# A change to a kernel

A Trainium2 kernel in raw Bass. Each change is traced through the code before it is run; then its result is given, and at the end why.

## The inputs

From the reference program:

~~~python
D_MODEL = 1024
BATCH = 1
SEQ = 512
DEPTH = 1
MIX_DIM = D_MODEL
RWKV_HEADS = 8
RWKV_HEAD_DIM = 64
RWKV_DIM = RWKV_HEADS * RWKV_HEAD_DIM
LORA_W = 64
LORA_A = 64
LORA_G = 128
DIFF_HEADS = 4
DIFF_HEAD_DIM = 64
DIFF_DIM = DIFF_HEADS * 2 * DIFF_HEAD_DIM
RWKV_COLS = 3 * RWKV_DIM + LORA_W + LORA_A + LORA_G
DIFF_COLS = 3 * DIFF_DIM
IN_COLS = RWKV_COLS + DIFF_COLS
Q_BLOCK = 128
D_FF = 2816
CONV_WIDTH = 3
DECAY_SCALE = math.exp(-0.5)
RWKV_LN_EPS = 64e-5
NORM_EPS = 1e-6
SUBLN_EPS = 1e-5
NEG_INF = -1e30
D_CONV = D_MODEL // 2
D_POOL = D_MODEL // 2
D_SC = D_MODEL // 2
CONV_A_K = 31
SC_K = 3
POOL_WINDOWS = (2, 4, 8, 16)
N_POOL_GROUPS = len(POOL_WINDOWS)
POOL_GROUP_DIM = D_POOL // N_POOL_GROUPS
POOL_OUT_DIM = D_MODEL // N_POOL_GROUPS
MAX_WINDOW = max(POOL_WINDOWS)
N_BRANCH = 3
PROJ_SPLITS = (D_CONV, 2 * D_CONV, 2 * D_CONV + D_POOL, 2 * D_CONV + D_POOL + D_SC,
               2 * D_CONV + D_POOL + 2 * D_SC, 2 * D_CONV + D_POOL + 3 * D_SC)
def setup_inputs(seed=0):
    out = dict(first_inputs(seed))
    for name, value in second_inputs(seed + 1).items():
        if name != "x":
            out[name + "_2"] = value
    return out
def setup_inputs(seed=0):
    import zlib
    import numpy as np
    out = dict(_drawn_inputs(seed))
    spreads = {}
    factors = {'k_k': 6.963,
     'ln_x_b': 4.177,
     'lambda_q1': 5.401,
     'conv_b': 2.723,
     'norm_mix_g_2': 3.634,
     'conv_a_b_2': 21.926,
     'ln_a_g_2': 34.076,
     'ln_a_b_2': 30.727,
     'pool_scale_2': 7.391,
     'norm_x_g_2': 8.0,
     'norm_mem_g_2': 8.0,
     'norm_ffn_g_2': 4.288,
     'b_rg_2': 29.867,
     'b_re_2': 49.485,
     'norm_f_g_2': 7.901}
    for name, (base, spread) in spreads.items():
        noise = np.random.default_rng([zlib.crc32(name.encode()), seed]).standard_normal(out[name].shape)
        drawn = base * np.exp(spread * noise) if base else spread * noise
        out[name] = __import__('jax').numpy.asarray(drawn.astype(out[name].dtype))
    for name, factor in factors.items():
        out[name] = (out[name] * factor).astype(out[name].dtype)
    return out
~~~

## The kernel

This version passes the check below. Parts that the changes do not touch are left out, as marked.

~~~python
import math
from contextlib import ExitStack
import concourse.bass as bass
from concourse import mybir
F32 = mybir.dt.float32
F32R = mybir.dt.float32r
ALU = mybir.AluOpType
ACT = mybir.ActivationFunctionType
AX = mybir.AxisListType
P = 128
D = 1024
S = 512
# ... lines 13 to 67 left out
def build(nc, xT, memT, wstream, params, consts, lora, poolw, normf, out):
    with ExitStack() as ctx:
# ... lines 70 to 173 left out
        most = at("most", [2], ar + 57 * KB + 384)
# ... lines 175 to 223 left out
        names = ("lam_dot lora_act at_sc at_mx at_e at_p at_t at_te at_o at_sq at_ss at_sd at_done rk_up rk_upg "
# ... lines 225 to 230 left out
                 "f_toke f_mask f_count f_flag f_g f_idx f_tx f_xh f_xl f_silu f_hid f_ht f_hh f_hl f_y f_ye "
# ... lines 232 to 342 left out
        def _(pe):
# ... lines 344 to 662 left out
                    block_tiles(n + 1 + x, t + 4 + 2 * x, (n + 1 + x) % RING, (t + 4 + 2 * x) % 4)
                    pooled(4 * q + x)
            for b in range(4):
                n, t = B0["gate"] + 10 + b, T0["gate"] + 24 + 2 * b
                block_tiles(n, t, n % RING, t % 4)
                if b == 0:
                    pe.wait_ge(s["la_in"], 1)
                    mm(mb[:, 0, :], ones, sqa[:, :], start=True, stop=True).then_inc(s["la_mu"], 1)
                elif b == 1:
                    pe.wait_ge(s["la_sum"], 4)
                    for x in range(TT):
                        last = mm(mb[:, 1, x:x + 1], sqa[:, x * P:(x + 1) * P], ones[:, 0:1], start=True,
                                  stop=True)
                    last.then_inc(s["la_var"], 1)
                elif b == 2:
                    pe.wait_ge(s["la_rr"], 1)
                    for y in range(TT):
                        last = mm(mb[:, 1, y * P:(y + 1) * P], hn[:, y:y + 1].to_broadcast([P, P]), ident,
                                  start=True, stop=True)
                    last.then_inc(s["la_sp"], 1)
            for b in range(2):
                half_tiles(B0["gate"] + 14 + b, T0["gate"] + 32 + 4 * b, (AH, AL), None if b else s["ac_ready"])
            stage_blocks("o", 1, (s["mg_ready"], KT + 1))
            norm_sums(5, 2)
            stage_blocks("o", 1, None, start=1)
            norm_spread(5, 2)
            stage_blocks("o", 2, None, start=2)
            stage_blocks("kv", 4, (s["mem_ready"], 1), (MH, ML), ns=N_MEM)
            for b in range(4, 8):
                token_tiles(B0["kv"] + b, T0["kv"] + 2 * b, (MH, ML), ((0,), (1,)))
            norm(6)
            stage_blocks("q", 4, (xn_ready, 25))
            def x_scores(u):
                h, i = divmod(u, TT)
                pe.wait_ge(evac, T0["q"] + 8)
                if u >= 3:
                    pe.wait_ge(s["xs_e"], u - 2)
                for k in range(2):
                    last = mm(x_bank(u), QX[:, 2 * h + k, i * P:(i + 1) * P], KX[:, 2 * h + k, :],
                              start=(k == 0), stop=(k == 1))
                last.then_inc(s["xs_sc"], 1)
            def x_turn(u):
                pe.wait_ge(s["xs_p"], u + 1)
                if u >= 2:
                    pe.wait_ge(s["xs_te"], u - 1)
                for j in range(2):
                    last = nc.tensor.transpose(mb[:, 2 + u % 2, j * P:(j + 1) * P], PX[:, u % 2, j * P:(j + 1) * P],
                                               ident)
                last.then_inc(s["xs_t"], 1)
            def x_out(h):
                pe.wait_ge(s["xs_te"], TT * (h + 1))
                if h:
                    pe.wait_ge(s["xs_done"], 2 * h)
                for v in range(2):
                    for j in range(2):
                        last = mm(acc[:, v, :], VX[:, j, h * 256 + v * P:h * 256 + (v + 1) * P], PTx[:, j, :],
                                  start=(j == 0), stop=(j == 1))
                    last.then_inc(s["xs_o"], 1)
            x_scores(0)
            x_scores(1)
            for u in range(4 * TT):
                if u + 2 < 4 * TT:
                    x_scores(u + 2)
                x_turn(u)
                if u % TT == TT - 1:
                    x_out(u // TT)
            def router(k):
                pe.wait_ge(s["rx_lo"], k + 1)
                return mm3(mb[:, 2, :], (wrh[:, k, :], wrl[:, k, :]), (XRH[:, k, :], XRL[:, k, :]), k == 0, k == KT - 1)
            for b in range(4):
                stage_blocks("xo", 1, (s["xs_done"], 1) if b == 0 else None, start=b)
                if b:
                    router(2 * b - 2)
                    router(2 * b - 1)
            router(6)
            router(7).then_inc(s["rt_lg"], 1)
            norm_sums(7)
            pe.wait_ge(s["rt_exp"], 1)
            pe.wait_ge(evac, T0["xo"] + 8)
            for t in range(TT):
# ... lines 743 to 749 stand in the diff
                for t in range(TT):
                    last = mm(mb[:, 2 + e % 2, t * P:(t + 1) * P], gcur[:, t, e:e + 1].to_broadcast([P, P]), ident,
                              start=True, stop=True)
                last.then_inc(s["f_ht"], 1)
            def slot_rows(g):
                for e in range(4):
                    if e == 0 or g == 0:
                        pe.wait_ge(s["f_g"], 4 * g + (e + 1 if g == 0 else 4))
                    if g == 0 and e >= 2:
                        pe.wait_ge(s["f_idx"], e - 1)
                    for t in range(TT):
                        last = mm(mb[:, e % 2 if g == 0 else 1, 8 * g + 2 * e:8 * g + 2 * e + 2], G1[:, t, e, :],
                                  tokr[:, t, :], start=(t == 0), stop=(t == TT - 1))
                    if g == 0:
                        last.then_inc(s["f_count"], 1)
                if g:
                    last.then_inc(s["f_count"], 4)
            def turn_slots(i, e):
                pe.wait_ge(s[f"in_row{e}"], i * 16 + 16)
                pair = 0 if isinstance(i, int) and (i, e) == (0, 1) else 2
                if not isinstance(i, int) or (i, e) > (0, 1):
                    pe.wait_ge(s["f_xl"], i * 8 + 2 * e)
                for k in range(KT):
                    last = nc.tensor.transpose(acc[:, pair + k // 4, (k % 4) * P:(k % 4 + 1) * P],
                                               XSL[:, e, k * P:(k + 1) * P], ident)
                last.then_inc(s["f_tx"], 1)
            def turn_rows(q):
                t, half = q // 2, q % 2
                for k in range(4):
                    last = nc.tensor.transpose(acc[:, 2 + q % 2, k * P:(k + 1) * P],
                                               XT[:, 4 * half + k, t * P:(t + 1) * P], ident)
                last.then_inc(s["f_tok"], 1)
            def gathered(i, first=False, last_group=False):
                n0, t0 = B0["moe"], T0["moe"]
                if first:
                    pe.wait_ge(s["f_xl"], 4)
                def turn_hidden(b):
                    pe.wait_ge(s["f_hid"], i * 8 + (b + 1))
                    if b >= 2:
                        pe.wait_ge(s["f_hl"], i * 8 + (b - 1))
                    else:
                        pe.wait_ge(s["f_ye"], i * 8 + 1)
                    nc.tensor.transpose(mb[:, 2 + b % 2, 0:P], tmp[:, b % 2, P:2 * P], ident).then_inc(s["f_ht"], 1)
                for b in range(8):
                    pe.wait_ge(split_done, i * 12 + (n0 + b + 1))
                    if b >= 2:
                        pe.wait_ge(s["f_hid"], i * 8 + (b - 1))
                    e, slot = b // 2, (n0 + b) % RING
                    for k in range(KT):
                        if b % 2 == 0 and k % 4 == 0:
                            pe.wait_ge(s["f_xl"], i * 8 + (2 * e + k // 4 + 1))
                        last = mm3(acc[:, b % 2, 0:2 * P],
                                   (XH[:, k, e * P:(e + 1) * P], XL[:, k, e * P:(e + 1) * P]),
                                   (wh[:, slot, k].rearrange("p a b -> p (a b)"),
                                    wl[:, slot, k].rearrange("p a b -> p (a b)")), k == 0, k == KT - 1)
                    last.then_inc(acc_ready, 2)
                    if b:
                        turn_hidden(b - 1)
                    if first and b < 4:
                        turn_slots(b // 2, (2 + b) % 4)
                    elif b % 2 and not last_group:
                        turn_slots(i + 1, e)
                    if first and b in (5, 7):
                        slot_rows(2 + b // 7)
                    if b % 2 and last_group:
                        for q in (b - 1, b):
                            pe.wait_ge(s["f_toke"], 8 + max(0, q - 1))
                            turn_rows(q)
                turn_hidden(7)
                if first:
                    pe.wait_ge(s["f_idx"], 16)
                for b in range(4):
                    slot = (n0 + 8 + b) % RING
                    pe.wait_ge(split_done, i * 12 + (n0 + 8 + b + 1))
                    for e in range(4):
                        if b >= 2 and e % 2 == 0:
                            pe.wait_ge(s["f_ye"], i * 8 + (2 * (b - 2) + e // 2 + 2))
                        for x in (2 * e, 2 * e + 1):
                            if b == 0:
                                pe.wait_ge(s["f_hl"], i * 8 + (x + 1))
# ... lines 830 to 877 left out
            def link(ins):
                chain_n[0] += 1
                ins.then_inc(achain, 1)
                act.wait_ge(achain, chain_n[0])
# ... lines 882 to 1305 left out
        def _(dve):
            v = nc.vector
            state = {"sem": dchain, "base": 0, "n": 0}
            def link(ins):
                state["n"] += 1
                ins.then_inc(state["sem"], 1)
                dve.wait_ge(state["sem"], state["base"] + state["n"])
# ... lines 1313 to 1592 left out
            def group(name, i, hidden, last=False):
# ... lines 1594 to 1602 left out
                else:
                    gsrc = gateg[:, :, :, :].rearrange("p g t e -> p (g t e)")
                    src = gsrc[:, 16 * i:16 * i + 16] if not loop_i else gsrc[:, bass.ds(i * 16, 16)]
                    v.tensor_copy(gcur[:, :, :].rearrange("p t e -> p (t e)"), src).then_inc(s["f_g"], 1)
# ... lines 1607 to 1905 left out
            def place_first():
                link(v.tensor_copy(pcur[:, :, :], posn[:, 0]))
                for e in range(5):
                    if e < 4:
                        v.tensor_tensor(G1[:, :, e, :], cs("count").unsqueeze(1).to_broadcast([P, TT, P]),
                                        pcur[:, :, e:e + 1].to_broadcast([P, TT, P]),
                                        ALU.is_equal).then_inc(s["f_g"], 1)
                    if e:
                        dve.wait_ge(s["f_count"], e + 1)
                        v.tensor_copy(rows_in[:, e - 1:e], mb[:, (e - 1) % 2, 2 * e - 2:2 * e - 1]).then_inc(s["f_idx"], 1)
            def place(g):
                link(v.tensor_copy(pcur[:, :, :], posn[:, g]))
                v.tensor_tensor(G1[:, :, :, :].rearrange("p t e c -> p (t e) c"),
                                cs("count").unsqueeze(1).to_broadcast([P, 16, P]),
                                pcur[:, :, :].rearrange("p t e -> p (t e)").unsqueeze(2).to_broadcast([P, 16, P]),
                                ALU.is_equal).then_inc(s["f_g"], 4)
            def place_rows(g):
                dve.wait_ge(s["f_count"], 4 * g + 5)
                rows = mb[:, 1, 8 * g:8 * g + 8].rearrange("p (e x) -> p e x", x=2)[:, :, 0]
                v.tensor_copy(rows_in[:, 4 * g:4 * g + 4], rows).then_inc(s["f_idx"], 4)
            def find_slots():
                r = lambda j: rt[:, j, :].rearrange("p (t c) -> p t c", t=TT)
                by_e = rt3[:, :, :, :].rearrange("p t g e -> p g t e")
                base = cs("base").rearrange("p (g e) -> p g e", g=4).unsqueeze(2).to_broadcast([P, 4, TT, 4])
                link(v.tensor_tensor(by_e, posn[:, :, :, :], base, ALU.add))
                link(v.tensor_tensor(by_e, by_e, r(5).rearrange("p t g -> p g t").unsqueeze(3).to_broadcast([P, 4, TT, 4]),
                                     ALU.mult))
                link(v.tensor_reduce(r(7), rt3[:, :, :, :].rearrange("p t g e -> p t e g"), AX.X, ALU.add))
                for x, hot in enumerate((15, 18)):
                    link(v.tensor_tensor(r(8), r(7), r(hot), ALU.mult))
                    link(v.tensor_reduce(slot_of[:, x, :], r(8), AX.X, ALU.add))
                v.tensor_copy(rows_out[:, :, :], slot_of[:, :, :]).then_inc(s["f_mask"], 1)
            def slots_lower(i, e):
                pair = 0 if isinstance(i, int) and (i, e) == (0, 1) else 2
                for h in range(2):
                    dve.wait_ge(s["f_xh"], i * 8 + (2 * e + h + 1))
                    dst = slice(4 * h, 4 * h + 4), slice(e * P, (e + 1) * P)
                    v.tensor_tensor(XL[:, dst[0], dst[1]], acc[:, pair + h, :].rearrange("p (k c) -> p k c", k=4),
                                    XH[:, dst[0], dst[1]].bitcast(F32), ALU.subtract).then_inc(s["f_xl"], 1)
            def gathered(i, first=False, last=False):
                def hidden_lower(b):
                    dve.wait_ge(s["f_hh"], i * 8 + (b + 1))
                    v.tensor_tensor(GHL[:, b, :], mb[:, 2 + b % 2, 0:P], GHH[:, b, :].bitcast(F32),
                                    ALU.subtract).then_inc(s["f_hl"], 1)
                for b in range(8):
                    dve.wait_ge(s["f_silu"], i * 8 + (b + 1))
                    v.tensor_tensor(tmp[:, b % 2, P:2 * P], acc[:, b % 2, P:2 * P], tmp[:, b % 2, 0:P],
                                    ALU.mult).then_inc(s["f_hid"], 1)
                    low_moe(b + 3, i)
                    if b:
                        hidden_lower(b - 1)
                    if first and b < 4:
                        slots_lower(b // 2, (2 + b) % 4)
                    elif b % 2 and not last:
                        slots_lower(i + 1, b // 2)
                    if first and b in (4, 6):
                        place(b // 2)
                    if first and b in (5, 7):
                        place_rows(b // 2)
                low_moe(11, i)
                hidden_lower(7)
                for b in range(3):
                    low_moe(12 + b, i)
            def weighted(h, t):
                dve.wait_ge(s[f"in_row{t}"], 32 * h + 96)
                c = slice(h * S, (h + 1) * S)
                for x in range(2):
                    ins = v.scalar_tensor_tensor(out=XTK[:, t, c], in0=YG[x][:, t, :], scalar=wtwo[:, x, t:t + 1],
                                                 in1=XTK[:, t, c], op0=ALU.mult, op1=ALU.add)
                    if x == 0:
                        link(ins)
                ins.then_inc(s["xf_ready" if h else "f_w"], 1)
            def final(t):
                dve.wait_ge(s["fs_ready"], t + 1)
                link(v.reciprocal(fsd[:, t:t + 1], fsd[:, t:t + 1]))
                v.scalar_tensor_tensor(out=XTK[:, t, :], in0=XTK[:, t, :], scalar=fsd[:, t:t + 1], in1=NF[:, :],
                                       op0=ALU.mult, op1=ALU.mult).then_inc(s["final_ready"], 1)
            norm_recip(7)
            route()
            dve.wait_ge(s["f_count"], 1)
# ... lines 1986 to 1992 stand in the diff
            crowded = dve.value_load(flag[0:1, 0:1])
            place(1)
            place_rows(1)
            find_slots()
            slots_lower(0, 0)
            slots_lower(0, 1)
            dve.wait_ge(in_rest, 64)
            with dve.If(crowded > 0):
                dve.wait_ge(s["stored"], 16 * TT)
                v.nop().then_inc(s["f_idx"], 8)
                for g in range(4):
                    for e in range(4):
                        dve.wait_ge(s[f"in_row{e}"], 16 * g + 16)
                    if g < 3:
                        v.nop().then_inc(s["f_tx"], 4 if g else 2)
                v.nop().then_inc(s["y_out0"], 16 * 4)
                v.nop().then_inc(s["y_out1"], 16 * 4)
                for h in range(2):
                    for t in range(TT):
                        dve.wait_ge(s[f"in_row{t}"], 32 * h + 96)
                    if h == 0:
                        v.nop().then_inc(s["f_w"], TT)
                operand(7, "norm_ffn")
                loop(3, 16 + 8, lambda i: group("moe", i, 8))
                group("moe", 3, 8, last=True)
                for t in range(TT):
                    final(t)
            with dve.Else():
                before = dict(state)
                state.update(sem=s["fchain"], base=0, n=0)
                gathered(0, first=True)
                with dve.Fori(1, 3) as i:
                    gathered(i)
                gathered(3, last=True)
                for t in range(TT):
                    weighted(0, t)
                for t in range(TT):
                    weighted(1, t)
                    if t:
                        final(t - 1)
                final(TT - 1)
                state.update(before)
def pack(inputs):
    import numpy as np
    g = {n: np.asarray(a) for n, a in inputs.items()}
    W = {n: g[n][0] for n in ("w_in", "w_out", "w_up", "w_down", "w_in_2", "w_a_out_2", "w_c_out_2", "w_o_2",
                              "w_xq_2", "w_xkv_2", "w_xo_2", "w_e_gate_2", "w_e_up_2", "w_e_down_2")}
    def tile(w, c):
        t = w[:, c:c + P].reshape(-1, P, P).transpose(1, 0, 2)
        if t.shape[1] < KT:
            t = np.concatenate([t, np.zeros((P, KT - t.shape[1], P), t.dtype)], axis=1)
        return t
    tiles = []
    order = [12 * P, 13 * P] + [c * P for c in (4, 5, 6, 7, 0, 1, 2, 3, 8, 9, 10, 11)] \
        + [c * P for c in range(14, 26)]
    tiles += [tile(W["w_in"], c) for c in order]
    tiles += [tile(W["w_out"], m * P) for m in range(KT)]
    for a, b in ((0, 8), (8, 16), (16, 22)):
        for h in range(a, b):
            tiles += [tile(W["w_up"], h * P), tile(W["w_up"], D_FF + h * P)]
        tiles += [tile(W["w_down"][a * P:b * P], m * P) for m in range(KT)]
    w2 = W["w_in_2"]
    for c in range(4):
        tiles += [tile(w2, c * P), tile(w2, 512 + c * P)]
    for c in range(4):
        tiles += [tile(w2, o + c * P) for o in (2560, 1536, 2048)]
    tiles += [tile(w2, 1024 + c * P) for c in range(4)]
    def pair(w, m):
        return np.concatenate([tile(w, m * P)[:, :4], tile(w, (m + 1) * P)[:, :4]], axis=1)
    for q in range(2):
        tiles += [pair(W["w_c_out_2"], 4 * q), pair(W["w_c_out_2"], 4 * q + 2)]
        for m in range(4 * q, 4 * q + 4):
            tiles += [tile(w2, 3072 + x * D + m * P) for x in (2, 1)]
    tiles += [tile(w2, 3072 + m * P) for m in range(KT)]
    tiles += [pair(W["w_a_out_2"], m) for m in range(0, KT, 2)]
    tiles += [tile(W["w_o_2"], m * P) for m in range(KT)]
    tiles += [tile(W["w_xkv_2"], m * P) for m in range(2 * KT)]
    tiles += [tile(W["w_xq_2"], m * P) for m in range(KT)]
    tiles += [tile(W["w_xo_2"], m * P) for m in range(KT)]
    down = W["w_e_down_2"].reshape(-1, D)
# ... lines 2073 to 2146 left out
~~~

## The check

Each version is built for the chip and then run in the instruction-level simulator with its race detector on. The run must end, and the outputs must be finite and agree with the reference within bounds. A version can fail by a data race, a semaphore race, a deadlock, NaN or inf, wrong values, a read of memory that it has not written, or a refusal by the build. The simulator fills memory that was never written with NaN and refuses most reads of bytes that still belong to an earlier tile.

## Change 1, to the kernel above

~~~diff
--- before.py
+++ after.py
@@ -743,7 +743,7 @@
                 last = nc.tensor.transpose(acc[:, t, 0:P], LGT[:, t * P:(t + 1) * P], ident)
             last.then_inc(s["rt_lg"], 1)
             def spread_gate(i, e):
-                pe.wait_ge(s["f_g"], i + 1)
+                pe.wait_ge(s["f_g"], i + 9)
                 if not isinstance(i, int) or 4 * i + e >= 2:
                     if isinstance(i, int) or e >= 2:
                         pe.wait_ge(s["hid_ready"], i * 8 + (22 + 2 * (e - 1)))
@@ -1986,7 +1986,7 @@
             v.tensor_tensor(posn[:, :, :, :], mb[:, 0, 0:TT * 16].rearrange("p (t g e) -> p g t e", t=TT, g=4),
                             chosen[:, :, :, :].bitcast(F32), ALU.mult)
             link(v.tensor_reduce(most[:, 0:1], mb[:, 0, TT * 16:TT * 16 + 16], AX.X, ALU.max))
-            link(v.tensor_scalar(most[:, 1:2], most[:, 0:1], P + 0.5, None, ALU.is_gt))
+            link(v.tensor_scalar(most[:, 1:2], most[:, 0:1], 0.5, None, ALU.is_gt))
             v.tensor_copy(flag[:, :], most[:, 1:2]).then_inc(s["f_flag"], 1)
             place_first()
             dve.wait_ge(s["f_flag"], 1)
~~~

### Trace

1. Hunk 1: in `spread_gate(i, e)` on PE, the wait on `f_g` rises from `i + 1` to `i + 9`. It guards reads of `gcur` and writes of PSUM banks `mb[:, 2]` and `mb[:, 3]`. Hunk 2: on DVE, the threshold that makes `most[:, 1:2]` falls from `P + 0.5` to `0.5`. That value becomes `flag`, which `crowded` loads. No tile, shape or space changes.

2. What does the threshold do? `most[:, 0:1]` is a maximum over 16 values of `mb[:, 0, TT * 16:TT * 16 + 16]`, and the old comparison with 128.5 shows they are per-expert counts against 128 slots. With 512 tokens some count is at least 1, so the comparison gives 1.0. `with dve.If(crowded > 0)` is then taken on every run, and the `Else` holding `gathered`, `weighted` and the second `final` loop is dead. The operand 0.5 is an fp32 immediate like the old one, so it stays legal. The branch computes the expert layer through `group("moe", ...)`, so it is a real fallback and not a stub.

3. Is `i + 9` reachable and exact? Increments of `f_g` on DVE: `place_first` has e = 0..3 at `.then_inc(s["f_g"], 1)`, giving 4. `place(1)` adds 4, giving 8. Both stand before the `If`. `place(2)` and `place(3)` are inside `gathered`, hence not run. `group` copies `gcur` with `.then_inc(s["f_g"], 1)`: group 0 gives 9, group 1 gives 10, group 2 gives 11, group 3 gives 12. PE waits 9, 10, 11, 12. Each wait is met exactly by its own copy.

4. Would the old number have served the taken branch? For i = 0 it waited for 1, which the first `G1` comparison meets, so `gcur` could have been read unwritten. For i = 3 it waited for 4, also met by `place_first`. Hunk 1 therefore closes a fault that hunk 2 would otherwise expose.

5. Do the earlier PE waits on `f_g` still hold? `slot_rows(0)` waits 1, 2, 3, 4 and `slot_rows(1)` waits 8, all supplied before the branch. `slot_rows(2)` and `slot_rows(3)` belong to `gathered`. These close.

6. Bank reuse in `spread_gate`: for i = 0, e = 2 waits `hid_ready` at 24 and e = 3 at 26. For a loop index, e = 0 and 1 take no `hid_ready` wait, so `mb[:, 2]` could still be in use from the preceding group. With `i + 9` the wait is tied to DVE's copy for this group. Whether that copy stands behind the preceding group's readers lies in the omitted part of `group`. For i = 3, e = 0 waits 24 + 20 = 44 and needs no such argument.

7. Counts for the transfers in the taken branch: `f_idx` has 4 from `place_first` and 4 from `place_rows(1)`, and the nop adds 8, giving 16 as the other path does. For `f_tx`, the `turn_slots(0, 0)` and `(0, 1)` calls of the preamble cannot be located on PE; if they give 2, the nops add 2 + 4 + 4, giving 12, enough for three refills of the four `XSL` rows. The `in_row` waits run through 16, 32, 48, 64, then 96 and 128.

8. Can those nops fire too early? The Trainium skill's PSUM page warns that a nop does not signal completion of earlier engine work. Here the `f_idx` nop follows `link` waits in `find_slots`, later than `place_rows(1)`, and `slots_lower` waits as well as `stored` at 64. The `f_tx` nops follow the `in_row` waits, with no reader of those later rows in the printed DVE branch. No count is borrowed from unfinished DVE work.

9. The nops on `y_out0` and `y_out1` release gathers that read expert rows nobody stored in this branch. Is that a read of unwritten memory? The gathers and the DRAM buffer's initial contents are in left-out parts. Printed DVE code uses `YG` only in `weighted`, which is dead here. DVE waits for `in_row` 96 and 128 before `operand(7, "norm_ffn")`, so landed rows cannot overwrite its later work. This stays an open risk.

10. Ending: the taken branch runs `operand`, three looped groups, group 3, then `final(t)` for four tiles. Dense groups cover all 16 experts, so values should agree with the reference.

11. Weighing: no printed line fails, and the 8 + 1 arithmetic of hunk 1 fits the forced branch exactly. The riskiest access is PE's read of `gcur`, closed by `pe.wait_ge(s["f_g"], i + 9)` against 8 earlier increments. Remaining risk lies in the hidden fallback code of the other engines and the dummy gathers. The forecast is a pass, with moderate confidence.

Verdict before the run: it passes the check (chance of passing: 62 in 100).

### Result

The version passed the check.

## Why change 1 passed

A near version read memory that it had not written, or went out of bounds:

~~~text
RuntimeError: Attempt to read data for sbuf tensor gcur_105 (id: 62) accessed memory that's uninitialized
~~~

From that version to this one:

~~~diff
--- before.py
+++ after.py
@@ -744,5 +744,5 @@
             last.then_inc(s["rt_lg"], 1)
             def spread_gate(i, e):
-                pe.wait_ge(s["f_g"], i + 1)
+                pe.wait_ge(s["f_g"], i + 9)
                 if not isinstance(i, int) or 4 * i + e >= 2:
                     if isinstance(i, int) or e >= 2:
~~~

The lowered threshold makes `crowded > 0` true, since some count exceeds 0.5, so the `If` branch with its `group` calls now runs. The risky access is PE's first read of `gcur` in `spread_gate`. On `f_g`, `place_first` gives 4 increments and `place(1)` gives 4, all before the branch; the `gcur` copy of group 0 brings 9. `pe.wait_ge(s["f_g"], i + 9)` thus waits for that copy, and for 10, 11 and 12 in the later groups.

The near version keeps threshold 0.5 and waits `i + 1`. The value 1 is met by the first `ALU.is_equal` of `place_first`, long before `v.tensor_copy(gcur[...])`. PE then used `gcur[:, t, e:e + 1]` unwritten, which is the message on `gcur_105`. The rule is in the code: on a semaphore that only rises, a wait for one particular increment must also count every increment ordered before it, here 8 on `f_g` before the `gcur` copy; the message fits this.

The original kernel has the same `i + 1`. It was likely protected because no count in the check's inputs passed `P + 0.5`, so `crowded` stayed 0 and the code path was not taken.

The trace in hindsight. The forecast was right. Steps 3 and 4 decided it: 4 + 4 + 1 = 9, with 10, 11 and 12 after, against an old wait of 1 already met. The near run confirms step 4's "`gcur` could have been read unwritten". Steps 6, 7 and 9 rested on left-out lines: the copy's order in `group`, the place of the first two `turn_slots` calls, and the gathers after the `y_out0` and `y_out1` nops. The pass settles these for the simulator on these inputs, and step 10's agreement of values too; a chip was not run.

To carry over. When a change forces a rarely taken branch, recount each semaphore shared with code before the branch: the first wait inside for work done in the branch must exceed all increments already made, here 8 on `f_g`.
